# A change to a kernel

A Trainium2 kernel in raw Bass. Each change is traced through the code before it is run; then its result is given, and at the end why.

## The inputs

From the reference program:

~~~python
D_MODEL = 2048
BATCH = 1
SEQ = 256
DEPTH = 1
N_BRANCH = 4
BRANCH_WIDTH = D_MODEL // 4
LRU_WIDTH = BRANCH_WIDTH
LRU_BLOCKS = 8
LRU_BLOCK_DIM = LRU_WIDTH // LRU_BLOCKS
LRU_CONV = 4
LRU_C = 8.0
POOL_WIDTH = BRANCH_WIDTH
POOL_WINDOWS = (2, 4, 8, 16)
POOL_GROUPS = 4
POOL_GROUP_DIM = POOL_WIDTH // POOL_GROUPS
SCONV_WIDTH = BRANCH_WIDTH
SCONV_K = 3
ATTN_HEADS = 8
HEAD_DIM = BRANCH_WIDTH // ATTN_HEADS
ATTN_WIDTH = ATTN_HEADS * HEAD_DIM
Q_BLOCK = 128
D_FF = 4 * D_MODEL
EPS = 1e-6
IN_SIZES = (LRU_WIDTH, POOL_WIDTH, 3 * SCONV_WIDTH, 3 * ATTN_WIDTH, ATTN_HEADS, N_BRANCH * D_MODEL)
N_IN = sum(IN_SIZES)
MIX_WIDTH = D_MODEL // 2
N_BRANCHES = 3
CHUNK = 128
GM_WIDTH = MIX_WIDTH
GM_GROUP_CH = 128
GM_GROUPS = GM_WIDTH // GM_GROUP_CH
S5_WIDTH = MIX_WIDTH
S5_GROUP_CH = 16
S5_GROUPS = S5_WIDTH // S5_GROUP_CH
S5_STATE = 64
DT_MIN = 1e-3
DT_MAX = 1e-1
SB_WIDTH = MIX_WIDTH
SB_HEAD_DIM = 128
SB_HEADS = SB_WIDTH // SB_HEAD_DIM
SB_BLOCK = 128
def setup_inputs(seed=0):
    out = dict(first_inputs(seed))
    for name, value in second_inputs(seed + 1).items():
        if name != "x":
            out[name + "_2"] = value
    return out
def setup_inputs(seed=0):
    import zlib
    import numpy as np
    out = dict(_drawn_inputs(seed))
    spreads = {}
    factors = {'lru_br': 32.478,
     'lru_bi': 22.932,
     'q_norm_g': 4.41,
     'k_norm_g': 4.533,
     'norm1_g_2': 2.731,
     'b_gate_2': 4.159,
     'gm_norm_g_2': 8.0,
     'gm_b_s_2': 3.024,
     's5_lambda_re_2': 64.0,
     's5_lambda_im_2': 64.0,
     's5_log_dt_2': 64.0,
     's5_b_re_2': 64.0,
     's5_b_im_2': 64.0,
     's5_c_re_2': 64.0,
     's5_c_im_2': 64.0,
     's5_b_glu_2': 64.0,
     'norm2_g_2': 5.715}
    for name, (base, spread) in spreads.items():
        noise = np.random.default_rng([zlib.crc32(name.encode()), seed]).standard_normal(out[name].shape)
        drawn = base * np.exp(spread * noise) if base else spread * noise
        out[name] = __import__('jax').numpy.asarray(drawn.astype(out[name].dtype))
    for name, factor in factors.items():
        out[name] = (out[name] * factor).astype(out[name].dtype)
    return out
~~~

## The kernel

This version passes the check below. Parts that the changes do not touch are left out, as marked.

~~~python
import concourse.bass as bass
from concourse import mybir
from contextlib import ExitStack
F32 = mybir.dt.float32
F32R = mybir.dt.float32r
ACT = mybir.ActivationFunctionType
ALU = mybir.AluOpType
AX = mybir.AxisListType.X
P = 128
T = 256
NT = T // P
D = 2048
KD = D // P
CH = 512
UK = 2
NCH = D // CH
FF = 8192
NF = FF // CH
RING = 4
EPS = 1e-6
SL = 1024
# ... lines 22 to 25 left out
        self.at = next(gen, None)
# ... lines 27 to 29 left out
def build(nc, A, out):
    with ExitStack() as ctx:
        def sb(name, shape, dt=F32):
            return ctx.enter_context(nc.sbuf_tensor(name, shape, dt))
        sems = {}
        def S(name):
            if name not in sems:
                sems[name] = ctx.enter_context(nc.semaphore(name))
            return sems[name]
        raw = sb("raw", [P, RING, UK * CH])
        whi = sb("whi", [P, RING, UK * CH], F32R)
        wlo = sb("wlo", [P, RING, UK * CH], F32R)
        XH = sb("XH", [P, KD, T], F32R)
        XL = sb("XL", [P, KD, T], F32R)
        NY = 24
        with nc.sbuf_tensor("Z", [P, 2 * NY * T], F32) as Z:
            pass
        Y = sb("Y", [P, 2 * NY * T], F32R)
        YH = Y[:, 0:NY * T].rearrange("p (k t) -> p k t", t=T)
        YL = Y[:, NY * T:2 * NY * T].rearrange("p (k t) -> p k t", t=T)
        with nc.sbuf_tensor("G", [P, 4 * SL], F32) as G:
            pass
        GR = sb("GR", [P, 4 * SL], F32R)
        NA = 14
        with nc.sbuf_tensor("W", [P, NA * SL], F32) as W:
# ... lines 55 to 67 left out
        banks = ctx.enter_context(nc.psum_tensor("banks", [P, 8, CH], F32))
        PA = [[banks[:, 2 * b + t, :] for t in range(NT)] for b in range(2)]
        PU = [banks[:, 4 + t, :] for t in range(NT)]
# ... lines 71 to 81 left out
        conv_w, conv_b, br, bi, lam = vA[:, 0:16], vA[:, 16:20], vA[:, 20:24], vA[:, 24:28], vA[:, 28:32]
# ... lines 83 to 93 left out
        def slot(t, i, n=1):
            return t[:, SL * i:SL * (i + n)]
        def ft(ap):
            return ap.rearrange("p (f t) -> p f t", t=T)
        def tok(ap, c=CH):
            return ap.rearrange("p (t c) -> p t c", c=c)
        X = tok(slot(W, 0, 4), D)
# ... lines 101 to 103 left out
        HB = [slot(W, 4 + i) for i in range(2)]
        B = 32
        M = tok(slot(W, 6, 4), D)
        TMP = [tok(slot(W, 10 + i)) for i in range(2)]
        ST = [tok(slot(W, i)) for i in range(2)]
        GT = [tok(slot(G, k)) for k in range(4)]
        def rows(name):
            return A[name][0].rearrange("(k p) n -> p k n", p=P)
# ... lines 112 to 139 left out
        blocks = (1, 2)
        u0, ts0, down0, find = {}, {}, {}, {}
        u = ts = 0
        counts = {"act": 0, "dve": 0}
        chunks = []
        for b in blocks:
# ... lines 146 to 152 left out
                    u += ch.nu
# ... lines 154 to 160 stand in the diff
        evict = {"act": S("acc_read_by_act"), "dve": S("acc_read_by_dve")}
        raw_in = [S(f"raw_in{i}") for i in range(RING)]
        hi_done, lo_done, used = S("whi_ready"), S("wlo_ready"), S("units_multiplied")
        ts_ready, ts_split = S("transposed"), S("transposes_split")
        NB = len(blocks)
        XS = [A["x"][0], A["x1"]]
# ... lines 167 to 173 stand in the diff
            return S(f"y{b}{k}_ready")
        QT1, KT1 = ft(slot(Z, 4)), ft(slot(Z, 5))
# ... lines 176 to 183 left out
        L_X, L_U, L_R, L_G, L_T, L_A = (ft(slot(W, i)) for i in (2, 3, 4, 5, 6, 7))
        P_X, P_P, P_Q = (ft(slot(W, i)) for i in (8, 9, 10))
# ... lines 186 to 259 left out
        def split_positions(b, ph):
            if ph == "a" and b == blocks[0]:
                return FIRST_SPLIT
            at = [p + 3 for p in pair_positions(b, ph)]
# ... lines 264 to 276 left out
        def x_chunk(b, ph, n):
            if ph == "m":
# ... lines 279 to 285 stand in the diff
            return ts0[b] + (16 if ph == "m" else 0)
        OUT_PARTS = [("dve", 1, 0, 0, SL), ("act", 1, 0, SL, D), ("dve", 2, 1, 0, 704), ("act", 2, 1, 1408, D), ("dve", 3, 1, 704, 1408)]
        LAST_TILES = [(2, 0), (3, 0), (2, 1), (3, 1)]
# ... lines 289 to 299 stand in the diff
                    if j == 0:
                        sp_.wait_ge(S("tables_saved"), 32 * S5_TILES // TG)
                    if j >= NTAB:
                        sp_.wait_ge(S("s5_state_ready"), j - NTAB + 1)
                    sp_.dma_start(TAB[j % NTAB], A["tables"][j]).then_inc(S(f"table_in{j % NTAB}"), 16)
# ... lines 305 to 309 left out
            for b in blocks:
                branch = Steps(tables() if b == 2 else iter(()))
                for ph in "ab":
                    for ch in plan[b, ph]:
                        for i in range(ch.nu):
# ... lines 315 to 319 left out
                            branch.upto(ch.u0 + i - u0[b, "a"])
                up = rows("w_mlp_up" if b == 1 else "w_mlp_in_2")
# ... lines 322 to 327 stand in the diff
                    for i in range(8):
                        n = i // 2
                        load(mlp_base(b, j), 8 + i, dn[:, bass.ds(j * 4 + UK * (i % 2), UK), CH * n:CH * n + CH])
# ... lines 331 to 336 stand in the diff
                sp_.wait_ge(S(f"{by}_scaled"), n)
                sp_.dma_start(out[0, P * t:P * t + P, lo_:hi_], XO[:, t, lo_:hi_]).then_inc(S("out_written"), 16)
            sp_.wait_ge(S("out_written"), 16 * len(OUT_PARTS))
        @block.gpsimd
        def _(pool):
            count = [0]
# ... lines 343 to 488 left out
        def _(act):
            st = {"hi": 0, "sq": 0, "norm": 0, "n": 0}
            def chain(ins):
                st["n"] += 1
                ins.then_inc(S("act_chain"), 1)
                act.wait_ge(S("act_chain"), st["n"])
# ... lines 495 to 504 stand in the diff
                    st["hi"] += 1
            def squares(n, need, junk=12):
                act.wait_ge(*need)
                if st["sq"]:
                    act.wait_ge(S("squares"), st["sq"])
                for t in range(NT):
                    a(slot(W, junk)[:, CH * t:CH * t + CH], X[:, t, CH * n:CH * n + CH], ACT.Square,
                      accum_out=sq[:, NCH * t + n:NCH * t + n + 1]).then_inc(S("squares"), 1)
                st["sq"] += NT
# ... lines 514 to 518 left out
            def norm(b, ph):
                at = [9, 10, 11, 12] if (b, ph) == (blocks[0], "a") else [3, 4, 5, 6] if ph == "a" else [-32 + 8 * n + 12 for n in range(3)] + [4]
# ... lines 521 to 652 left out
            def lru():
# ... lines 654 to 662 left out
                a(LE, LE, ACT.Exp, scale=-1.0).then_inc(S("z_exp"), 1)
# ... lines 664 to 666 left out
                a(CUM[0:8], PU[1][0:8, 0:T]).then_inc(S("forget_copied"), 1)
                for f in range(4):
# ... lines 669 to 688 stand in the diff
                    yield PMQ[h] + 2
# ... lines 690 to 699 left out
            def attn1():
                for i in range(2):
                    yield (17, 22)[i]
                    act.wait_ge(S("qk_ms"), i + 1)
                    a(r16, s16, ACT.Sqrt).then_inc(S("qk_root"), 1)
                yield 26
                act.wait_ge(S("stage_turned1"), 1)
# ... lines 707 to 719 stand in the diff
                    act.wait_ge(S("row_max"), h + 1)
# ... lines 721 to 724 left out
                    a(p_[:, P:3 * P], PU[0][:, P:3 * P], ACT.Exp, bias=mx[:, 1:2], accum_out=rsm[:, 1:2]).then_inc(S("p_exp"), 1)
# ... lines 726 to 826 left out
            def mlp(b):
# ... lines 828 to 839 left out
                def hidden_hi(j, to=0):
                    act.wait_ge(S("hidden_turned"), j + 1 + chunk0(b))
                    if not to:
                        act.wait_ge(used, mlp_base(b, j))
                    kt = KD + 4 * to
                    a(YH[:, kt:kt + 4, :], ft(HB[0])).then_inc(S("hidden_hi"), 1)
                def body(j):
# ... lines 847 to 850 left out
                    for i in range(4, 12):
                        hi(base, i)
# ... lines 853 to 858 stand in the diff
                moved(0, base, 0, 8, 2 * first_up(b))
                hi(base, 4)
                moved(0, base, 8, 8, 2 * first_up(b))
                for i in range(5, 7):
                    hi(base, i)
# ... lines 864 to 872 stand in the diff
                st["hi"] = mlp_base(b, NF - 1)
            def last_squares():
                b = blocks[-1]
# ... lines 876 to 882 stand in the diff
                        act.wait_ge(S("last_added"), i + 1)
                        act.wait_ge(S("squares"), st["sq"])
                        a(slot(W, 6)[:, CH * t:CH * t + CH], X[:, t, CH * n:CH * n + CH], ACT.Square,
                          accum_out=sq[:, NCH * t + n:NCH * t + n + 1]).then_inc(S("squares"), 1)
# ... lines 887 to 925 left out
        def _(dve):
            st = {"lo": 0, "norm": 0, "n": 0, "added": 0}
            tt, ts, stt = nc.vector.tensor_tensor, nc.vector.tensor_scalar, nc.vector.scalar_tensor_tensor
            def chain(ins):
                st["n"] += 1
                ins.then_inc(S("dve_chain"), 1)
# ... lines 932 to 939 stand in the diff
                    st["lo"] += 1
            def mean_square():
                m = st["norm"]
                st["norm"] += 1
                dve.wait_ge(S("squares"), NT * NCH * (m + 1))
# ... lines 945 to 1037 left out
            def lru():
# ... lines 1039 to 1067 left out
                for f in range(4):
                    yield (43, 46, 48, 51)[f]
                    dve.wait_ge(S("stage_turned1"), 3)
                    x, u_ = L_X[:, f, :], L_U[:, f, :]
                    chain(ts(u_, x, conv_w[:, 12 + f:13 + f], conv_b[:, f:f + 1], ALU.mult, ALU.add))
                    for k in (2, 1, 0):
# ... lines 1074 to 1076 left out
                        ins = stt(u_[:, s:T], x[:, 0:T - s], conv_w[:, 4 * k + f:4 * k + f + 1], u_[:, s:T], ALU.mult, ALU.add)
                        if k:
# ... lines 1079 to 1104 stand in the diff
                yield 55
# ... lines 1106 to 1108 left out
                src, dst = P_X, P_P
                for i, s in enumerate((1, 2, 4, 8)):
# ... lines 1111 to 1113 left out
                    src, dst = dst, (P_Q if dst is P_P else P_P)
# ... lines 1115 to 1157 left out
            def attn1():
                for i, (m, f) in enumerate(((Q1, 1.0 / 8), (K1, 1.0))):
# ... lines 1160 to 1174 left out
                    yield (19, 24)[i]
# ... lines 1176 to 1199 stand in the diff
                    dve.wait_ge(S("scored"), h + 1)
# ... lines 1201 to 1204 left out
                    ts(mx, mx, -1.0, None, ALU.mult).then_inc(S("row_max"), 1)
# ... lines 1206 to 1345 left out
            def mlp(b):
# ... lines 1347 to 1353 left out
                def hidden_lo(j, to=0):
                    dve.wait_ge(S("hidden_hi"), j + 1 + chunk0(b))
                    kt = KD + 4 * to
                    tt(YL[:, kt:kt + 4, :], ft(HB[0]), YH[:, kt:kt + 4, :].bitcast(F32), ALU.subtract)\
                        .then_inc(S("hidden_split"), 1)
                def add(base, n):
                    dve.wait_ge(used, base + (8 + 2 * n + 2))
                    down_add(n)
                def body(j, first):
# ... lines 1363 to 1378 left out
                    else:
                        hidden_lo(j)
                        lo(base, 5)
# ... lines 1382 to 1396 stand in the diff
                    dve.wait_ge(S("tables_saved"), 32 * S5_TILES // TG)
                hidden_lo(NF - 1, 1)
                st["lo"] = mlp_base(b, NF - 1)
            def down_add(n):
                for t in range(NT):
                    ins = tile_add(n, t)
                ins.then_inc(evict["dve"], 1)
# ... lines 1404 to 1406 left out
            def down_adds(b):
                last = mlp_base(b, NF - 1)
                for n, p, at in ((2, -7, 0), (3, -5, 0), (0, -4, 1), (1, -2, 1), (2, 0, 1), (3, 2, 1)):
# ... lines 1410 to 1412 left out
                    dve.wait_ge(used, last + (2 * n + 2) if at else last - 6 + 2 * n)
                    down_add(n)
            def gained():
                for n in range(2):
# ... lines 1417 to 1423 stand in the diff
                    ins.then_inc(S("gained"), 1)
# ... lines 1425 to 1463 left out
        def _(pe):
            st = {"norm": 0, "sb": 0, "s5_out": 0}
            def mm(out_, l, r, start=True, stop=True, **kw):
                return nc.tensor.matmul(out_, l, r, start=start, stop=stop, **kw)
            def tr(out_, in_):
# ... lines 1469 to 1478 stand in the diff
                return ins
            def bank_free(q):
                n = pe_pairs.index(q)
                if n >= 2:
                    pe.wait_ge(ts_split, pe_pairs[n - 2] + 1)
# ... lines 1484 to 1497 left out
            def lru():
                yield 7
                pe.wait_ge(S("wf_split"), 1)
                for k in range(KD):
                    mm(PU[1][0:16, 0:T], wfhl[:, k, :], XH[:, k, :], start=k == 0, stop=False, skip_group_check=True)
                    ins = mm(PU[1][0:8, 0:T], wfhl[:, k, 0:8], XL[:, k, :], start=False, stop=k == KD - 1,
                             skip_group_check=True)
# ... lines 1505 to 1514 left out
                mm(PU[1][0:8, P:T], LS[:, 8:16], UP[:, 0:P], start=False, skip_group_check=True).then_inc(S("forget_mm"), 1)
                for f in range(4):
                    yield LRUQ[f]
# ... lines 1518 to 1524 stand in the diff
                        ins = mm(PU[1][:, T * w:T * w + T], BD[:, w, f, :], L_U[:, f, :])
                    ins.then_inc(S("lru_mm"), 1)
# ... lines 1527 to 1533 stand in the diff
                        ins = mm(PU[1][:, T * g:T * g + T], PW[:, 2 * h + g, :], P_X[:, 2 * h + g, :])
# ... lines 1535 to 1537 left out
            def attn1_scores(h):
# ... lines 1539 to 1546 stand in the diff
                else:
# ... lines 1548 to 1556 left out
            def attn1():
                for h in range(8):
# ... lines 1559 to 1569 left out
                    if h + 1 < 8:
                        yield q0 + 5
# ... lines 1572 to 1578 stand in the diff
                    y = PT[1][:, T * (h % 2):T * (h % 2) + T]
                    kw = dict(stop=True, skip_group_check=True)
# ... lines 1581 to 1584 left out
            def s5_in():
                for m in range(16):
                    yield S5Q + S5D * m
                    i, c0 = m // 2, 64 * (m % 2)
# ... lines 1589 to 1706 left out
            def mlp(b):
                e0 = down0[b]
# ... lines 1709 to 1717 left out
                def body(j):
                    base = mlp_base(b, j)
                    if not (isinstance(j, int) and j == 0):
                        pe.wait_ge(S("relu_moved"), j + 1 + chunk0(b))
# ... lines 1722 to 1728 stand in the diff
                pairs = [Steps(x_pairs(after[0], "a"))] if after else []
                if after:
                    down(NF - 1, mlp_base(b, NF - 1), 0, 1, pairs)
                else:
# ... lines 1733 to 1739 stand in the diff
                    if i % 2 == 0:
                        pe.wait_ge(evict["dve"], e0 + n - 1)
                    unit(base, i, YH, YL, KD + 4 + UK * (i % 2), PA[n % 2], i % 2 == 0, i % 2 == 1)
                for n, t in LAST_TILES:
                    if t == 0:
                        pe.wait_ge(evict["dve"], e0 + n - 1)
                    for i in range(2 * n, 2 * n + 2):
                        ins = unit(base, i, YH, YL, KD + 4 + UK * (i % 2), PA[n % 2], i % 2 == 0, i % 2 == 1, [t])
                    ins.then_inc(S("last_tiles"), 1)
# ... lines 1749 to 1755 left out
            for b in blocks:
# ... lines 1757 to 1759 left out
                boundary = Steps(x_pairs(b, "m"))
# ... lines 1761 to 1767 stand in the diff
                        pe.wait_ge(yready(b, ch.tag[2]), YN[b, ch.tag[2]])
                    if ch.tag[0] == "glu":
                        pe.wait_ge(S("s5_g_split"), 2)
                    lh, ll = (XH, XL) if ch.lhs == "X" else (YH, YL)
# ... lines 1772 to 1825 left out
~~~

## The check

Each version is built for the chip and then run in the instruction-level simulator with its race detector on. The run must end, and the outputs must be finite and agree with the reference within bounds. A version can fail by a data race, a semaphore race, a deadlock, NaN or inf, wrong values, a read of memory that it has not written, or a refusal by the build. The simulator fills memory that was never written with NaN and refuses most reads of bytes that still belong to an earlier tile.

## Change 1, to the kernel above

~~~diff
--- before.py
+++ after.py
@@ -154,7 +154,7 @@
             u0[b, "m"] = u
             u += NF * 16
             down0[b] = counts["dve"]
-            counts["dve"] += NF * NCH
+            counts["dve"] += NF * NCH if b == 1 else 4 * (NF // 2 + 2)
             chunks += [None] * (len(chunks) % 2)
             ts0[b] = ts
             ts += 24
@@ -167,7 +167,35 @@
         def gates_of(b):
             return 4 if b == 1 else 3
         def mlp_base(b, j):
+            if b == 2 and isinstance(j, int) and j == NF - 1:
+                return LAST2
             return j * 16 + (u0[b, "m"] + 8)
+        MLP2 = u0[2, "m"]
+        GROUP0 = MLP2 + 24
+        FIRST_ORDER = "FFFFDFFFFFFDFFFFDDDUUUUUUUUDDD"
+        ORDER = "FFFFDFFFDFFFFDFFFDDDDUUDUUDUUDUUDDDDDD"
+        stream = []
+        for g in range(1, NF // 2 + 1):
+            kinds = FIRST_ORDER if g == 1 else ORDER if g < NF // 2 else "D" * 8
+            stream += [(kind, g, kinds[:p].count(kind)) for p, kind in enumerate(kinds)]
+        unit_at = {entry: GROUP0 + p for p, entry in enumerate(stream)}
+        LAST2 = GROUP0 + len(stream)
+        raw_units = list(range(GROUP0)) + [GROUP0 + p for p, entry in enumerate(stream) if entry[0] != "F"] + list(range(LAST2, LAST2 + 8))
+        raw_slot = {u_: n for n, u_ in enumerate(raw_units)}
+        PLACE = [(4, 0), (5, 0), (7, 0), (6, 0), (6, 1), (4, 1), (5, 1)]
+        P1, P2, Q3, Q5, P7, P6, Q4 = (banks[:, bk, T * e:T * e + T] for bk, e in PLACE)
+        B11, B21, B22, T1, T3, T2, T4 = FORM = [slot(W, 10), slot(W, 11), slot(W, 12), slot(W, 13), slot(G, 0), slot(G, 1), slot(G, 2)]
+        E1, U2, U3, V3 = (slot(G, 3)[:, T * i:T * i + T] for i in range(4))
+        HB2 = [[slot(W, 4 + 2 * c + i) for i in range(2)] for c in range(2)]
+        COMBINE = 14
+        def down_units(g):
+            return 16 if 1 < g < NF // 2 else 8
+        def down_of(g, i):
+            if down_units(g) == 16:
+                return i // 4, 2 * g - 2 + i % 4 // 2, i % 2
+            return i // 2, 1 if g == 1 else NF - 2, i % 2
+        def last_down0(b):
+            return down0[b] + (4 * (NF - 1) if b == 1 else 4 * (NF // 2 + 1))
         def chunk0(b):
             return NF * blocks.index(b)
         def yready(b, k):
@@ -279,7 +307,11 @@
                 return evict["dve"], find[(b, "out", n)].evicted
             if b == blocks[0]:
                 return S("first_x_in"), 16 * NCH
-            return evict["dve"], down0[b - 1] + 4 * (NF - 1) + n + 1
+            return evict["dve"], last_down0(b - 1) + n + 1
+        def kt8(ap):
+            return ap.rearrange("p (k t) -> p k t", t=P)
+        def SH(x, s):
+            return x[:, 4 * s:4 * s + 4, :].rearrange("p k t -> p (k t)")
         def first_up(b):
             return find[(b, "out", 2)].n % 2
         def pair_base(b, ph):
@@ -289,11 +321,41 @@
         block = ctx.enter_context(nc.Block())
         @block.sync
         def _(sp_):
+            def n_of(view):
+                return view.shape[-1]
             def load(base, i, view):
-                if not (isinstance(base, int) and base + i < RING):
+                if isinstance(base, int):
+                    n = raw_slot[base + i]
+                    if n >= RING:
+                        sp_.wait_ge(lo_done, raw_units[n - RING] + 1)
+                    i = n
+                else:
                     sp_.wait_ge(lo_done, base + (i - RING + 1))
-                sp_.dma_start(raw[:, i % RING, :].rearrange("p (k n) -> p k n", n=CH), view)\
+                sp_.dma_start(raw[:, i % RING, :].rearrange("p (k n) -> p k n", n=n_of(view)), view)\
                    .then_inc(raw_in[i % RING], 16)
+            def strassen_loads(up, dn):
+                for i in range(8):
+                    load(MLP2, 8 + i, up[:, UK * i:UK * i + UK, CH:2 * CH])
+                for i in range(8):
+                    n, k = i // 2, UK * (i % 2)
+                    load(MLP2, 16 + i, dn[:, k:k + UK, CH * n:CH * n + CH])
+                for kind, g, i in stream:
+                    c0 = 2 * CH * g
+                    if kind == "F" and i % 7 == 0:
+                        q = i // 7
+                        if (g, q) == (1, 0):
+                            sp_.wait_ge(S("combined"), COMBINE)
+                        else:
+                            sp_.wait_ge(lo_done, unit_at["F", g, 6] + 1 if q else unit_at["F", g - 1, 13] + 1)
+                        for to, k, c in ((B11, 4 * q, c0), (T3, 4 * q, c0 + CH), (B22, 8 + 4 * q, c0 + CH), (B21, 8 + 4 * q, c0)):
+                            sp_.dma_start(to.rearrange("p (k n) -> p k n", n=T), up[:, k:k + 4, c:c + T]).then_inc(S("quad_in"), 16)
+                    elif kind == "U":
+                        k, c = 4 * (i // 2), c0 + CH * (i % 2) + T
+                        load(0, unit_at[kind, g, i], up[:, k:k + 4, c:c + T])
+                    elif kind == "D":
+                        n, chunk, half = down_of(g, i)
+                        k = 4 * chunk + UK * half
+                        load(0, unit_at[kind, g, i], dn[:, k:k + UK, CH * n:CH * n + CH])
             def tables():
                 for j in range(S5_TILES):
                     yield S5Q + S5D * (j // 2) - (0 if j % 2 else 3) if j >= NTAB else 6 + j
@@ -322,6 +384,9 @@
                 dn = rows("w_mlp_down" if b == 1 else "w_mlp_out_2")
                 for i in range(8):
                     load(0, u0[b, "m"] + i, up[:, UK * i:UK * i + UK, 0:CH])
+                if b == 2:
+                    strassen_loads(up, dn)
+                    continue
                 with sp_.Fori(0, NF - 1) as j:
                     for i in range(8):
                         load(mlp_base(b, j), i, up[:, UK * i:UK * i + UK, bass.ds(j * CH + CH, CH)])
@@ -331,6 +396,9 @@
                 for i in range(8):
                     n, k = i // 2, 4 * (NF - 1) + UK * (i % 2)
                     load(mlp_base(b, NF - 1), i, dn[:, k:k + UK, CH * n:CH * n + CH])
+            for i in range(8):
+                n, k = i // 2, 4 * (NF - 1) + UK * (i % 2)
+                load(LAST2, i, rows("w_mlp_out_2")[:, k:k + UK, CH * n:CH * n + CH])
             for by, n, t, lo_, hi_ in OUT_PARTS:
                 if (by, t) == ("act", 1):
                     continue
@@ -495,10 +563,16 @@
             def a(out_, in_, f=ACT.Copy, **kw):
                 return nc.scalar.activation(out_, in_, f, **kw)
             def hi(base, i):
-                act.wait_ge(raw_in[i % RING], base * 4 + (16 * (i // RING) + 16))
-                if not (isinstance(base, int) and base + i < RING):
+                if isinstance(base, int):
+                    u_, n = base + i, raw_slot[base + i]
+                    act.wait_ge(raw_in[n % RING], 16 * (n // RING) + 16)
+                    if u_ >= RING:
+                        act.wait_ge(used, u_ - RING + 1)
+                    a(whi[:, u_ % RING, :], raw[:, n % RING, :]).then_inc(hi_done, 1)
+                else:
+                    act.wait_ge(raw_in[i % RING], base * 4 + (16 * (i // RING) + 16))
                     act.wait_ge(used, base + (i - RING + 1))
-                a(whi[:, i % RING, :], raw[:, i % RING, :]).then_inc(hi_done, 1)
+                    a(whi[:, i % RING, :], raw[:, i % RING, :]).then_inc(hi_done, 1)
             def hi_upto(n):
                 while st["hi"] < n:
                     hi(0, st["hi"])
@@ -669,20 +743,20 @@
                     yield LRUQ[f] + 2
                     act.wait_ge(S("lru_mm"), f + 1)
                     a(L_R[:, f, :], PU[1][:, 0:T], ACT.Identity, bias=br[:, f:f + 1])
-                    a(L_G[:, f, :], PU[1][:, T:2 * T], ACT.Identity, bias=bi[:, f:f + 1]).then_inc(S("lru_exp"), 1)
+                    a(L_G[:, f, :], PU[1][:, T:2 * T], ACT.Identity, bias=bi[:, f:f + 1]).then_inc(S("lru_pre"), 1)
                 for k, m in enumerate((L_R, L_G)):
                     yield 78 + k
-                    act.wait_ge(S("lru_exp"), 4)
-                    a(m, m, ACT.Sigmoid).then_inc(S("lru_gates"), 1)
+                    act.wait_ge(S("lru_pre"), 4)
+                    a(m, m, ACT.Sigmoid).then_inc(S("lru_pre"), 1)
                 yield 82
-                act.wait_ge(S("log_a"), 1)
+                act.wait_ge(S("lru_dve"), 1)
                 a(L_T, L_R, ACT.Tanh)
-                a(L_A, L_R, ACT.Exp).then_inc(S("lru_a"), 1)
+                a(L_A, L_R, ACT.Exp).then_inc(S("lru_act"), 1)
                 yield 86
-                act.wait_ge(S("lru_1ma2"), 1)
-                a(L_R, L_T, ACT.Sqrt).then_inc(S("lru_sqrt"), 1)
+                act.wait_ge(S("lru_dve"), 2)
+                a(L_R, L_T, ACT.Sqrt).then_inc(S("lru_act"), 1)
                 yield 91
-                act.wait_ge(S("lru_h"), 1)
+                act.wait_ge(S("lru_dve"), 3)
                 a(YH[:, 0:4, :], L_U).then_inc(S("y_hi10"), 1)
             def pool_sconv():
                 for h in range(2):
@@ -707,13 +781,13 @@
                 for e in range(2):
                     half = slice(64 * e, 64 * e + 64)
                     ins = a(QS[half, :, e, :], QT1[half])
-                ins.then_inc(S("q_hi"), 1)
+                ins.then_inc(S("qk_hi"), 1)
                 for e in range(2):
                     yield 33 + e
                     act.wait_ge(S("stage_turned1"), 2)
                     for to in range(2):
                         ins = a(KH[64 * to:64 * to + 64, :, e, :], KT1[64 * e:64 * e + 64])
-                    ins.then_inc(S("k_hi"), 1)
+                    ins.then_inc(S("qk_hi"), 1)
                 for h in range(8):
                     q0 = HQ1 + 5 * h
                     yield q0 + 2
@@ -853,6 +927,67 @@
                     for i in range(4):
                         moved(j + 1, base + 8, 4 * i, 4)
                         hi(base, 12 + i)
+                def form_hi(s):
+                    act.wait_ge(S("combined"), (5, 8, 6, 10)[s])
+                    if s == 0:
+                        act.wait_ge(used, MLP2)
+                    a(SH(XH, s), slot(W, 10 + s)).then_inc(S("forms_hi"), 1)
+                def unit_hi(kind, g, i):
+                    u_ = unit_at[kind, g, i]
+                    if kind != "F":
+                        hi(0, u_)
+                        return
+                    q, f = 2 * (g - 1) + i // 7, i % 7
+                    if f < 3:
+                        act.wait_ge(S("quad_in"), 64 * (q + 1))
+                    else:
+                        act.wait_ge(S("t_sums"), 4 * q + (1, 2, 3, 4)[f - 3])
+                    act.wait_ge(used, u_ - RING + 1)
+                    a(whi[:, u_ % RING, :], FORM[f]).then_inc(hi_done, 1)
+                def half_moved(g, s, c, first):
+                    if first == 0 and c == 0:
+                        act.wait_ge(S("hidden_split"), chunk0(2) + 2 * g)
+                        if s == 0:
+                            act.wait_ge(S("combined"), COMBINE + 4 * g)
+                        else:
+                            act.wait_ge(used, unit_at["U", g, 7] + 1)
+                    bank = ((5, 6), (4, 7))[s][c]
+                    for m in range(first, first + 8):
+                        tq, fq = m // 4, m % 4
+                        src = banks[B * tq:B * tq + B, bank, :].rearrange("p (t k q f) -> p t k q f", t=NT, q=4, f=B)
+                        dst = HB2[c][0][B * fq:B * fq + B, :].rearrange("p (k t q i) -> p t k q i", t=NT, q=4, i=B)
+                        ins = a(dst[:, :, 2 * s:2 * s + 2, tq, :], src[:, :, :, fq, :], ACT.Relu)
+                    if first == 8 and s == 1:
+                        ins.then_inc(S("relu_moved"), 1)
+                    elif first == 8 and c == 1:
+                        ins.then_inc(S("half_moved"), 1)
+                def chunk_hi(n):
+                    act.wait_ge(S("hidden_turned"), n + 1 + chunk0(2))
+                    act.wait_ge(used, unit_at["D", n // 2, down_units(n // 2) - 1] + 1)
+                    kt = KD + 4 * (n % 2)
+                    a(YH[:, kt:kt + 4, :], ft(HB2[n % 2][0])).then_inc(S("hidden_hi"), 1)
+                def strassen():
+                    for p, (kind, g, i) in enumerate(stream):
+                        if p == 1:
+                            hidden_hi(1, 1)
+                        unit_hi(kind, g, i)
+                        for s in range(2):
+                            last = ("F", g, 13) if s == 0 else ("U", g, 7)
+                            if kind == "D" and g == NF // 2:
+                                continue
+                            at = GROUP0 + p - unit_at[last]
+                            if s == 0 and at == 3:
+                                act.wait_ge(used, unit_at[last] + 1)
+                                a(E1, P1).then_inc(S("forms_hi"), 1)
+                            if 4 <= at < 8 and s == 0:
+                                half_moved(g, 0, (at - 4) // 2, 8 * (at % 2))
+                            if s == 1 and g == 1 and at == 3:
+                                for n in range(4):
+                                    half_moved(g, 1, n // 2, 8 * (n % 2))
+                            if s == 1 and g > 1 and 2 <= at < 6:
+                                half_moved(g, 1, (at - 2) // 2, 8 * (at % 2))
+                        if g > 1 and kind == ("F" if g < NF // 2 else "D") and i in (1, 2):
+                            chunk_hi(2 * g - 3 + i)
                 base = mlp_base(b, 0)
                 for i in range(4):
                     hi(base, i)
@@ -864,9 +999,17 @@
                 hidden_hi(0)
                 for i in range(7, 12):
                     hi(base, i)
+                    if b == 2 and i >= 10:
+                        form_hi(2 * (i - 10))
                 for i in range(4):
                     moved(1, base + 8, 4 * i, 4)
                     hi(base, 12 + i)
+                    if b == 2 and i < 2:
+                        form_hi(2 * i + 1)
+                if b == 2:
+                    strassen()
+                    st["hi"] = LAST2
+                    return
                 with act.Fori(1, NF - 1) as j:
                     body(j)
                 hidden_hi(NF - 1, 1)
@@ -876,7 +1019,7 @@
                 a(r16, s16, ACT.Sqrt)
                 for n in range(2):
                     yield -1
-                    squares(n, (evict["dve"], down0[b] + 4 * (NF - 1) + n + 1), 6)
+                    squares(n, (evict["dve"], last_down0(b) + n + 1), 6)
             def last_tile(t):
                 for i, (n, tile) in enumerate(LAST_TILES):
                     if tile == t:
@@ -932,8 +1075,8 @@
                 dve.wait_ge(S("dve_chain"), st["n"])
             def lo(base, i):
                 dve.wait_ge(hi_done, base + (i + 1))
-                tt(wlo[:, i % RING, :], raw[:, i % RING, :], whi[:, i % RING, :].bitcast(F32), ALU.subtract)\
-                    .then_inc(lo_done, 1)
+                at, n = ((base + i) % RING, raw_slot[base + i] % RING) if isinstance(base, int) else (i % RING, i % RING)
+                tt(wlo[:, at, :], raw[:, n, :], whi[:, at, :].bitcast(F32), ALU.subtract).then_inc(lo_done, 1)
             def lo_upto(n):
                 while st["lo"] < n:
                     lo(0, st["lo"])
@@ -1079,26 +1222,26 @@
                             chain(ins)
                     ins.then_inc(S("lru_u"), 1)
                 yield 80
-                dve.wait_ge(S("lru_gates"), 1)
+                dve.wait_ge(S("lru_pre"), 5)
                 for f in range(4):
                     ins = ts(L_R[:, f, :], L_R[:, f, :], LS[:, 16 + f:17 + f], None, ALU.mult)
-                ins.then_inc(S("log_a"), 1)
+                ins.then_inc(S("lru_dve"), 1)
                 yield 81
-                dve.wait_ge(S("lru_gates"), 2)
+                dve.wait_ge(S("lru_pre"), 6)
                 chain(tt(L_G, L_G, L_U, ALU.mult))
                 yield 84
-                dve.wait_ge(S("lru_a"), 1)
+                dve.wait_ge(S("lru_act"), 1)
                 chain(tt(L_U, L_A, L_A, ALU.mult))
                 chain(stt(L_T, L_U, 1.0, L_T, ALU.add, ALU.mult))
                 yield 85
-                ts(L_T, L_T, -1.0, 1.3e-35, ALU.mult, ALU.max).then_inc(S("lru_1ma2"), 1)
+                ts(L_T, L_T, -1.0, 1.3e-35, ALU.mult, ALU.max).then_inc(S("lru_dve"), 1)
                 yield 87
-                dve.wait_ge(S("lru_sqrt"), 1)
+                dve.wait_ge(S("lru_act"), 2)
                 chain(tt(L_G, L_G, L_R, ALU.mult))
                 for f in range(4):
                     yield 88 + f // 2
                     ins = nc.vector.tensor_tensor_scan(L_U[:, f, :], L_A[:, f, :], L_G[:, f, :], 0.0, ALU.mult, ALU.add)
-                ins.then_inc(S("lru_h"), 1)
+                ins.then_inc(S("lru_dve"), 1)
                 yield 92
                 y_lo(1, 0, 0, 4, L_U, 1)
             def pool():
@@ -1176,24 +1319,24 @@
                     tt(flat, flat, qg[:, i, :].unsqueeze(1).to_broadcast([P, 16, 64]), ALU.mult).then_inc(S("qk_normed"), 1)
                 for e in range(2):
                     yield 27 + e
-                    dve.wait_ge(S("q_hi"), 1)
+                    dve.wait_ge(S("qk_hi"), 1)
                     own, other = slice(64 * e, 64 * e + 64), slice(64 - 64 * e, 128 - 64 * e)
                     ins = tt(QS[other, :, e, :], QT1[own], QS[own, :, e, :].bitcast(F32), ALU.subtract)
-                ins.then_inc(S("q_split"), 1)
+                ins.then_inc(S("qkv_split"), 1)
                 yield 29
-                dve.wait_ge(S("q_split"), 1)
+                dve.wait_ge(S("qkv_split"), 1)
                 dve.wait_ge(evict["act"], find[(1, "v", 0)].evicted)
                 for t in range(NT):
                     ins = stt(V1L[:, t, :], PA[find[(1, "v", 0)].n % 2][t], RS[0][:, t:t + 1], V1H[:, t, :].bitcast(F32),
                               ALU.mult, ALU.subtract)
-                ins.then_inc(S("v_split"), 1)
+                ins.then_inc(S("qkv_split"), 1)
                 for e in range(2):
                     own = slice(64 * e, 64 * e + 64)
                     for to in range(2):
                         yield 34 + 2 * e + to
-                        dve.wait_ge(S("k_hi"), e + 1)
+                        dve.wait_ge(S("qk_hi"), e + 2)
                         ins = tt(KL[64 * to:64 * to + 64, :, e, :], KT1[own], KH[own, :, e, :].bitcast(F32), ALU.subtract)
-                ins.then_inc(S("k_split"), 1)
+                ins.then_inc(S("qkv_split"), 1)
                 for h in range(8):
                     q0 = HQ1 + 5 * h
                     yield q0 + 2
@@ -1382,15 +1525,108 @@
                         lo(base, 6)
                     for i in range(7, 14):
                         lo(base, i)
+                        if first and b == 2:
+                            for n in range(2 * (i - 7), 2 * (i - 7) + 2):
+                                if n < 10:
+                                    form_step(n)
+                                else:
+                                    form_lo(n - 10)
                     add(base, 0)
                     lo(base, 14)
                     square(j + 1)
                     lo(base, 15)
                     add(base, 1)
                     turned(j + 1)
+                def form_step(n):
+                    h11, h12 = YH[:, 0:8, 0:P].bitcast(F32), YH[:, 8:16, 0:P].bitcast(F32)
+                    h21, h22 = YH[:, 0:8, P:T].bitcast(F32), YH[:, 8:16, P:T].bitcast(F32)
+                    l11, l12 = YL[:, 0:8, 0:P].bitcast(F32), YL[:, 8:16, 0:P].bitcast(F32)
+                    l21, l22 = YL[:, 0:8, P:T].bitcast(F32), YL[:, 8:16, P:T].bitcast(F32)
+                    s1, s2, s3, s4 = (kt8(slot(W, 10 + i)) for i in range(4))
+                    d1, d2, d3, d4 = (kt8(slot(G, i)) for i in range(4))
+                    to, x, y, op = ((d1, h21, h22, ALU.subtract), (d2, l21, l22, ALU.subtract), (d3, h11, h21, ALU.subtract),
+                                    (d4, l11, l21, ALU.subtract), (s1, d1, d2, ALU.add), (s3, d3, d4, ALU.add),
+                                    (s2, s1, h11, ALU.subtract), (s2, s2, l11, ALU.subtract), (s4, s2, h12, ALU.add),
+                                    (s4, s4, l12, ALU.add))[n]
+                    if n >= 4:
+                        dve.wait_ge(S("combined"), n if n > 5 else n)
+                    tt(to, x, y, op).then_inc(S("combined"), 1)
+                def form_lo(s):
+                    dve.wait_ge(S("forms_hi"), s + 1)
+                    s = (0, 2, 1, 3)[s]
+                    tt(SH(XL, s), slot(W, 10 + s), SH(XH, s).bitcast(F32), ALU.subtract).then_inc(S("combined"), 1)
+                def t_sum(q, n):
+                    if n == 0:
+                        dve.wait_ge(S("quad_in"), 64 * (q + 1))
+                    if n >= 2:
+                        dve.wait_ge(S("t_sums"), 4 * q + (1, 3)[n - 2])
+                    to, x, y = ((T1, T3, B11), (T3, T3, B22), (T2, T1, B22), (T4, T2, B21))[n]
+                    tt(to, x, y, ALU.add).then_inc(S("t_sums"), 1)
+                def unit_lo(kind, g, i):
+                    u_ = unit_at[kind, g, i]
+                    if kind != "F":
+                        lo(0, u_)
+                        return
+                    q, f = 2 * (g - 1) + i // 7, i % 7
+                    if f < 4:
+                        t_sum(q, f)
+                    dve.wait_ge(hi_done, u_ + 1)
+                    tt(wlo[:, u_ % RING, :], FORM[f], whi[:, u_ % RING, :].bitcast(F32), ALU.subtract).then_inc(lo_done, 1)
+                def combine(g):
+                    c0 = COMBINE + 4 * (g - 1)
+                    dve.wait_ge(used, unit_at["F", g, 13] + 1)
+                    dve.wait_ge(S("forms_hi"), 4 + g)
+                    tt(U2, E1, P6, ALU.add).then_inc(S("combined"), 1)
+                    tt(P2, E1, P2, ALU.add)
+                    dve.wait_ge(S("combined"), c0 + 1)
+                    tt(U3, U2, P7, ALU.add).then_inc(S("combined"), 1)
+                    tt(V3, Q3, U2, ALU.subtract).then_inc(S("combined"), 1)
+                    dve.wait_ge(S("combined"), c0 + 2)
+                    tt(Q4, U3, Q4, ALU.add)
+                    tt(P7, Q5, U3, ALU.subtract)
+                    dve.wait_ge(S("combined"), c0 + 3)
+                    tt(Q5, V3, Q5, ALU.add).then_inc(S("combined"), 1)
+                def chunk_square(n):
+                    dve.wait_ge(S("relu_moved"), n + 1 + chunk0(2))
+                    hb = HB2[n % 2]
+                    tt(hb[1], hb[0], hb[0], ALU.mult).then_inc(S("hidden_ready"), 1)
+                def chunk_turned(n):
+                    dve.wait_ge(S("hidden_ready"), n + 1 + chunk0(2))
+                    nc.vector.transpose(HB2[n % 2][0], HB2[n % 2][1]).then_inc(S("hidden_turned"), 1)
+                def chunk_lo(n):
+                    dve.wait_ge(S("hidden_hi"), n + 1 + chunk0(2))
+                    kt = KD + 4 * (n % 2)
+                    tt(YL[:, kt:kt + 4, :], ft(HB2[n % 2][0]), YH[:, kt:kt + 4, :].bitcast(F32), ALU.subtract)\
+                        .then_inc(S("hidden_split"), 1)
+                def strassen():
+                    for p, (kind, g, i) in enumerate(stream):
+                        unit_lo(kind, g, i)
+                        if p in (1, 3):
+                            add(MLP2 + 8, 2 + p // 2)
+                        if p == 4:
+                            hidden_lo(1, 1)
+                        if p >= 4 and stream[p - 4][0] == "D":
+                            _, gd, d = stream[p - 4]
+                            per = down_units(gd) // 4
+                            if d % per == per - 1:
+                                dve.wait_ge(used, unit_at["D", gd, d] + 1)
+                                down_add(d // per)
+                        if g < NF // 2 and GROUP0 + p == unit_at["F", g, 13] + 4:
+                            combine(g)
+                        if g > 1 and kind == ("F" if g < NF // 2 else "D") and i < 4:
+                            (chunk_square, chunk_lo)[i // 2](2 * g - 2 + i % 2)
+                            if i < 2:
+                                chunk_turned(2 * g - 2 + i)
                 dve.wait_ge(S("rs_ready"), norms[b, "m"] + 1)
                 chain(tt(r2, rs, rs, ALU.mult))
+                if b == 2:
+                    dve.wait_ge(ts_split, ts0[2] + 24)
+                    dve.wait_ge(used, MLP2)
                 body(0, True)
+                if b == 2:
+                    strassen()
+                    st["lo"] = LAST2
+                    return
                 with dve.Fori(1, NF - 1) as j:
                     body(j, False)
                 if b != blocks[-1]:
@@ -1417,7 +1653,7 @@
                     yield (-3, 0)[n]
                     if n == 0:
                         dve.wait_ge(S("gain_in"), 16)
-                    dve.wait_ge(evict["dve"], down0[blocks[-1]] + 4 * (NF - 1) + n + 1)
+                    dve.wait_ge(evict["dve"], last_down0(blocks[-1]) + n + 1)
                     for t in range(NT):
                         c = slice(CH * n, CH * n + CH)
                         ins = tt(XO[:, t, c], X[:, t, c], GB[:, c], ALU.mult)
@@ -1469,10 +1705,11 @@
                 return nc.tensor.transpose(out_, in_, ident[:, :])
             def unit(base, i, lh, ll, kt, acc, first, last, tiles=range(NT)):
                 pe.wait_ge(lo_done, base + (i + 1))
+                at = (base + i if isinstance(base, int) else i) % RING
                 for k in range(UK):
                     for t in tiles:
                         for n, (l, w) in enumerate(((lh, whi), (lh, wlo), (ll, whi))):
-                            ins = mm(acc[t], l[:, kt + k, P * t:P * t + P], w[:, i % RING, CH * k:CH * k + CH],
+                            ins = mm(acc[t], l[:, kt + k, P * t:P * t + P], w[:, at, CH * k:CH * k + CH],
                                      start=first and k == 0 and n == 0, stop=last and k == UK - 1 and n == 2)
                 if tiles == range(NT):
                     ins.then_inc(used, 1)
@@ -1518,7 +1755,7 @@
                     pe.wait_ge(S("lru_u"), f + 1)
                     pe.wait_ge(S("small1_in"), 16 * 5)
                     if f:
-                        pe.wait_ge(S("lru_exp"), f)
+                        pe.wait_ge(S("lru_pre"), f)
                     else:
                         pe.wait_ge(S("cum_split"), 1)
                     for w in range(2):
@@ -1527,7 +1764,7 @@
                 for h in range(2):
                     yield PMQ[h]
                     pe.wait_ge(S("pool_done"), 1)
-                    pe.wait_ge(S("lru_exp"), 4)
+                    pe.wait_ge(S("lru_pre"), 4)
                     if h:
                         pe.wait_ge(S("pool_scaled"), 1)
                     for g in range(2):
@@ -1539,8 +1776,7 @@
                 i, e = h // 2, h % 2
                 s = PU[0]
                 if h == 0:
-                    pe.wait_ge(S("q_split"), 1)
-                    pe.wait_ge(S("k_split"), 1)
+                    pe.wait_ge(S("qkv_split"), 3)
                     pe.wait_ge(S("sel_ready"), 1)
                     pe.wait_ge(S("masks_ready"), 1)
                     pe.wait_ge(S("cum_split"), 1)
@@ -1572,7 +1808,7 @@
                         attn1_scores(h + 1)
                     yield q0 + 6
                     pe.wait_ge(S("p_split"), h + 1)
-                    pe.wait_ge(S("v_split"), 1)
+                    pe.wait_ge(S("qkv_split"), 2)
                     i = h // 2
                     if i >= 1 and h % 2 == 0:
                         pe.wait_ge(yready(1, 3), i)
@@ -1722,7 +1958,59 @@
                     for i in range(8):
                         unit(base, i, YH, YL, UK * i, PU, i == 0, i == 7)
                     down(j, base, 8)
+                def unit_form(g, i):
+                    u_ = unit_at["F", g, i]
+                    q, f = i // 7, i % 7
+                    if i == 0:
+                        pe.wait_ge(S("combined"), COMBINE)
+                        if g == 1:
+                            pe.wait_ge(S("relu_moved"), chunk0(2) + 2)
+                        else:
+                            pe.wait_ge(S("half_moved"), g - 1)
+                            pe.wait_ge(S("relu_moved"), chunk0(2) + 2 * g)
+                    pe.wait_ge(lo_done, u_ + 1)
+                    k0, t = ((0, 0), (8, 0), (12, None), (0, None), (8, None), (4, None), (8, P))[f]
+                    bank, e = PLACE[f]
+                    for k in range(4):
+                        if t is None:
+                            lh, ll = (kt8(SH(x, k0 // 4))[:, 4 * q + k, :] for x in (XH, XL))
+                        else:
+                            lh, ll = (x[:, k0 + 4 * q + k, t:t + P] for x in (YH, YL))
+                        for n, (l, w) in enumerate(((lh, whi), (lh, wlo), (ll, whi))):
+                            ins = mm(banks[:, bank, T * e:T * e + T], l, w[:, u_ % RING, T * k:T * k + T],
+                                     start=(q, f in (0, 1, 2, 3), k, n) == (0, True, 0, 0), stop=(q, k, n) == (1, 3, 2), skip_group_check=True)
+                    ins.then_inc(used, 1)
+                def unit_half(g, i):
+                    u_ = unit_at["U", g, i]
+                    if i == 0:
+                        pe.wait_ge(S("combined"), COMBINE + 4 * g)
+                    pe.wait_ge(lo_done, u_ + 1)
+                    bank = (4, 7)[i % 2]
+                    for k in range(4):
+                        for t in range(NT):
+                            for n, (l, w) in enumerate(((YH, whi), (YH, wlo), (YL, whi))):
+                                ins = mm(banks[:, bank, T * t:T * t + T], l[:, 4 * (i // 2) + k, P * t:P * t + P], w[:, u_ % RING, T * k:T * k + T],
+                                         start=(i // 2, k, t, n) == (0, 0, 0, 0), stop=(i // 2, k, n) == (3, 3, 2), skip_group_check=True)
+                    ins.then_inc(used, 1)
+                def strassen():
+                    for kind, g, i in stream:
+                        if kind == "F":
+                            unit_form(g, i)
+                        elif kind == "U":
+                            unit_half(g, i)
+                        else:
+                            n, chunk, half = down_of(g, i)
+                            if i == 0:
+                                pe.wait_ge(S("hidden_split"), chunk0(2) + (2 * g if g < NF // 2 else NF - 1))
+                            per = down_units(g) // 4
+                            if i % per == 0:
+                                pe.wait_ge(evict["dve"], e0 + 4 * g + n - 1)
+                            unit(0, unit_at[kind, g, i], YH, YL, KD + 4 * (chunk % 2) + UK * half, PA[n % 2], i % per == 0, i % per == per - 1)
                 body(0)
+                if b == 2:
+                    strassen()
+                    last_down(LAST2)
+                    return []
                 with pe.Fori(1, NF - 1) as j:
                     body(j)
                 after = blocks[blocks.index(b) + 1:][:1]
@@ -1733,7 +2021,7 @@
                     last_down(mlp_base(b, NF - 1))
                 return pairs
             def last_down(base):
-                e0 = down0[blocks[-1]] + 4 * (NF - 1)
+                e0 = last_down0(blocks[-1])
                 pe.wait_ge(S("hidden_split"), NF * NB)
                 for i in range(4):
                     n = i // 2
@@ -1761,7 +2049,7 @@
                 before += NCH * (gates_of(b) - 1)
                 for ch in plan[b, "a"] + plan[b, "b"]:
                     if (b, ch.tag[0]) == (1, "xp"):
-                        pe.wait_ge(S("v_split"), 1)
+                        pe.wait_ge(S("qkv_split"), 2)
                     if ch.n >= 2 and chunks[ch.n - 2] is not None:
                         pe.wait_ge(evict[chunks[ch.n - 2].by], chunks[ch.n - 2].evicted)
                     if ch.tag[0] == "prod":
~~~

### Trace

1. The hunks in order.
 - `down0`: `counts["dve"]` for block 2 becomes 40.
 - Constants: `stream`, `unit_at`, `raw_slot`, `LAST2`, PSUM `PLACE` (banks 4-7), `FORM` (W 10-13, G 0-2), `E1,U2,U3,V3` (G 3), `HB2` (W 4-7).
 - `x_chunk`, squares and `gained` use `last_down0`; `kt8` and `SH` are added.
 - Sync: ring loads through `raw_slot`, `strassen_loads`, `quad_in`, tail loads at `LAST2`.
 - Act: `hi`, renamed semaphores `lru_pre/lru_act/qk_hi`, `form_hi`, `unit_hi`, `half_moved`, `chunk_hi`.
 - DVE: `lo`, `lru_dve/qkv_split`, `form_step`, `form_lo`, `t_sum`, `combine`, chunk helpers.
 - PE: `unit` ring index, `unit_form`, `unit_half`, `strassen`, `last_down`.

2. Counts. `FIRST_ORDER` has 14 F, 8 D, 8 U = 30. `ORDER` has 14 F, 16 D, 8 U = 38. Groups 1..8 give 30 + 6·38 + 8 = 266, so `LAST2` = MLP2+290. Additions: 4 (chunk 0) + 8·4 + 4 = 40, which matches `4 * (NF // 2 + 2)`, and `last_down0` = down0+36. Down chunks: g=1 takes 1, g=2..7 take 2..13, g=8 takes 14, the tail takes 15. Each chunk appears once.

3. Merged semaphores. `lru_pre` gets 4 from the f loop, then 5 and 6 from the sigmoids; DVE waits 5 and 6. `lru_dve` is 1, 2, 3 and `lru_act` 1, 2 in yield order. `qk_hi` is q=1, k=2,3, waited with `e + 2`. `qkv_split` is q, v, k; PE waits 3 for scores and 2 for v. Each has one incrementing engine, so no foreign increment can meet a wait.

4. Ring. Can raw and whi slots drift apart? Before GROUP0 `raw_slot` is the identity. Afterwards F units take a whi/wlo slot but no raw slot. `load` waits `lo_done >= raw_units[n - RING] + 1`; `hi` waits raw_in at 16·(n//4)+16 and `used >= u_-3`; `lo` uses the two indices separately; PE reads `(base+i) % RING`. These agree.

5. Forms. `form_step` n=0..9 lifts `combined` to 10; s1 is complete at 5, s3 at 6, s2 at 8, s4 at 10, matching `(5, 8, 6, 10)[s]`. Act issues s = 0, 2, 1, 3; `form_lo` maps the same way and brings `combined` to 14 = COMBINE. XH is overwritten only after `used >= MLP2`. DVE reaches `form_lo(2)` after lo 13, while act issues form_hi(1) after hi 12 and form_hi(3) after hi 13, so no cycle. SH is 4·256 = 1024 elements, regrouped as 8·128.

6. Algebra. With T1=B12+B11, T2=T1+B22, T3=B12+B22, T4=T2+B21 and s1=A21−A22, s2=s1−A11, s3=A11−A21, s4=s2+A12, this is Winograd's form with signs moved. C11=P1+P2; C12=Q3−U2+Q5; C21=U3+Q4; C22=Q5−U3, where U2=P1+P6 and U3=U2+P7. `combine` computes exactly these. The lhs list (A11, A12, s4, s1, s3, s2, A22) pairs with FORM (B11, B21, B22, T1, T3, T2, T4). No sign error.

7. PSUM operands. The Trainium skill's PSUM page says a VectorE instruction may take at most one tensor input from PSUM. Each of the seven in `combine` has one: E1, U2, U3 and V3 are SBUF. All are fp32.

8. PSUM bits. `first_mm` clears a whole bank per quadrant, as the same page states. F starts f=0..3 on banks 4, 5, 7, 6 with q=0; f=4, 5, 6 land in the other halves of 6, 4, 5 afterwards, find clear bits and overwrite. q=1 accumulates. U starts only at t=0; t=1 in the same bank then overwrites. Fine.

9. Bank conflicts. PE U0 waits `combined >= COMBINE + 4g`; that count includes V3 reading bank 7 and, through `forms_hi >= 4+g`, act's read of P1. Act then reads banks 5 and 6 while PE writes 4 and 7. The next F0 waits half_moved g−1 and relu_moved 16+2g; group g−1 brings relu_moved to 16+2+2(g−1). D units stay in PA banks 0-3. Closed by those waits.

10. Weight quads. Four DMAs give 64; q+1 is loaded only after lo_done of F6 (or F13), which follows act's hi and all four t_sums. T3 is loaded with B12, read by T1, then updated in place. Hi waits t_sums 4q+1..4. For the first quad, `combined` 14 covers the readers of W 10-13.

11. Hidden chunks. For g=2: DVE at F0/F1 squares and turns chunks 2, 3; act chunk_hi(2), (3) at F1/F2 waits used past D(1,7); DVE splits at F2/F3; PE's D0 at p=4 waits hidden_split 16+4. Writing HB2 in group g waits hidden_split 16+2g, so chunk 2g−1 has been read. s=0 fills k 0:2, s=1 fills k 2:4; both precede relu_moved.

12. Deadlock test, g=8. D0 waits evict 31 (g=7 n=2; its D11 at local 33 is added at 37). D2 needs g=7 n=3, added by DVE at local 3; lo(D3) there needs only D0 used, and D0 needs hidden_split 31, supplied at i=2. D4 needs n=0, added at p=5, whose lo(D5) needs D2. D6 needs n=1, added at p=7, whose lo(D7) needs D4. Additions 2 and 3 remain for `down_adds`, which waits `last - 6 + 2 * n`: LAST2−2 and LAST2. No cycle.

13. Middle and first groups. In g=2, D8 at 26 needs n=0 added at 21, and D12 at 34 needs n=1 added at 27. In g=1, D4 at 18 needs n=0 added at 15. The `combine` at F13+4 waits E1, issued by act at F13+3, before the hi it would block. U7+5 = 36 fits inside 38; in group 1 U7+3 = 29 is the last entry.

14. Left-out lines: where GB and XO live and what gates the gain load are not printed. The new buffers leave W 8-9 untouched; nothing printed shows an overlap. XH, G and W 10-13 are guarded at entry by `ts_split` ts0[2]+24 and `used >= MLP2`.

15. Weighing. Counts, signs, banks and waits all agree in the places traced. The riskiest new access is PE's rewriting of banks 4 and 7 by U while the products are combined there; `pe.wait_ge(S("combined"), COMBINE + 4 * g)` closes it. What remains is the unseen gain buffer and the tail. The forecast is a pass.

Verdict before the run: it passes the check (chance of passing: 79 in 100).

### Result

The version passed the check. It also gave the right result on a Trainium2 chip.

## Why change 1 passed

A near version failed with a data race:

~~~text
RaceCondition: Single-core race (core 0)
READ(raw) without proper synchronization with prior op WRITE(raw) that updates raw_in3 to 3280, but this READ only waited on raw_in3 >= 3264. The prior op is SDMA packets on HWDGE queue of SP (qSPDynamicHW) engines 0,1,2,3,4,5,6,7,8,9,10,11,12,13,14,15 (#870 on engine 0).
Prior Instruction I-1432 :  SP DMACopy wait:S[wlo_ready]>=816 out=[dt.float32@raw_set+3072:[[4096, 128], [512, 2], [1, 512]]] in=[dt.float32@in_w_mlp_out_2_set+1573376:[[2048, 128], [262144, 2], [1, 512]]] queue=qSPDynamicHW mode=Copy oob_is_err=True cce_op=AluOpType.bypass single_packet=False ant_dge_precooked=True  update:S[raw_in3]+=16
[cut]
~~~

From that version to this one:

~~~diff
--- before.py
+++ after.py
@@ -1076,6 +1076,6 @@
             def lo(base, i):
                 dve.wait_ge(hi_done, base + (i + 1))
-                tt(wlo[:, i % RING, :], raw[:, i % RING, :], whi[:, i % RING, :].bitcast(F32), ALU.subtract)\
-                    .then_inc(lo_done, 1)
+                at, n = ((base + i) % RING, raw_slot[base + i] % RING) if isinstance(base, int) else (i % RING, i % RING)
+                tt(wlo[:, at, :], raw[:, n, :], whi[:, at, :].bitcast(F32), ALU.subtract).then_inc(lo_done, 1)
             def lo_upto(n):
                 while st["lo"] < n:
@@ -1706,8 +1706,9 @@
             def unit(base, i, lh, ll, kt, acc, first, last, tiles=range(NT)):
                 pe.wait_ge(lo_done, base + (i + 1))
+                at = (base + i if isinstance(base, int) else i) % RING
                 for k in range(UK):
                     for t in tiles:
                         for n, (l, w) in enumerate(((lh, whi), (lh, wlo), (ll, whi))):
-                            ins = mm(acc[t], l[:, kt + k, P * t:P * t + P], w[:, i % RING, CH * k:CH * k + CH],
+                            ins = mm(acc[t], l[:, kt + k, P * t:P * t + P], w[:, at, CH * k:CH * k + CH],
                                      start=first and k == 0 and n == 0, stop=last and k == UK - 1 and n == 2)
                 if tiles == range(NT):
~~~

The easiest place to break is the weight ring. `raw_units` omits the F units, so raw slots and whi/wlo slots drift apart from the first F onward. The code's rule is that each reader must use the slot its unit was loaded into.

In the near version `lo` read `raw[:, i % RING, :]`. The message's load writes `raw` at +3072, slot 3. Its source offset 1573376 is row 768, column 512, which makes it D(1,3). The value 3280 is 16·205, so its raw index is 819 and GROUP0 is 816.

D(1,1) stands at position 11 and is unit 827. Its raw index is 817, slot 1, but 827 % 4 = 3, so the old `lo` read slot 3. The load of D(1,3) carries only the wait for `wlo_ready` 816, and the highest wait before it on the sync queue, for the second weight quad, is 824; neither covers the `lo` of unit 827. The DVE read is ordered only behind the earlier slot-3 load, 3264. The shown part of the message does not name the reader, but the printed code leaves only this one: `hi` indexes `raw` by `raw_slot`, and, apart from the `lo` of unit 815 itself, which the load's wait for `wlo_ready` 816 covers, unit 827 is the only read of slot 3 by the old `lo` between the `hi` of unit 815, which waits for 3264, and the `hi` of D(1,3), which waits for 3280.

The passing `lo` takes `raw_slot[base + i] % RING` for raw and `(base + i) % RING` for whi/wlo. `load` then waits for exactly that slot's last reader.

The `unit` hunk matters at the tail. LAST2 is 1082, which is 2 mod 4, so `i % RING` would pick weights two slots away from where `hi` put them (not run separately).

The trace in hindsight. Step 4 decided it: it names the drift between the raw and whi slots and checks `load`, `hi`, `lo` and PE against each other, though without a worked unit such as 827. Steps 2 and 13 recount correctly: 266 stream entries, 40 additions. Step 12 has D11 at 33 and the evict counts right, but its ring dependencies are one unit too late: `hi` waits `used >= u_ - RING + 1`, which is the completion of unit `u_ - 4`, so lo(D3) needs D15 of group 7, lo(D5) needs D1 and lo(D7) needs D3, not D0, D2 and D4. The real waits are weaker, so its finding of no cycle stands. Step 1 is loose where `counts["dve"]` "becomes 40": it grows by 40.

Step 14 is false in "nothing printed shows an overlap". `M = tok(slot(W, 6, 4), D)` shares W 6-7 with `HB2[1]`, `TMP` shares W 10-11 with `FORM`, and `GT` covers the G slots. Its doubt about GB, XO and the gain load rested on left-out lines; the pass settles it for the simulator, and the chip run gave right results.

Step 15 calls the bank 4 and 7 reuse the riskiest access, while the run that failed broke in the ring of step 4.

To carry over. When some units stop using one of two rings that shared an index, compute both slot numbers for the first units after the split, and for a tail base that is not a multiple of the ring size, in every loader, reader and writer.
